# A change to a kernel

A Trainium2 kernel in raw Bass. Each change is traced through the code before it is run; then its result is given, and at the end why.

## The inputs

From the reference program:

~~~python
D_MODEL = 1024
BATCH = 1
SEQ = 512
DEPTH = 2
GLA_HEADS = 4
GLA_DK = 64
GLA_DV = 128
GLA_GATE_RANK = 16
GLA_GATE_TEMP = 16.0
GLA_CHUNK = 64
NSA_HEADS = 8
NSA_KV_GROUPS = 2
NSA_HPG = NSA_HEADS // NSA_KV_GROUPS
NSA_DH = 64
NSA_CMP_BLOCK = 32
NSA_CMP_STRIDE = 16
NSA_CMP_HIDDEN = 128
NSA_SEL_BLOCK = 64
NSA_TOPN = 16
NSA_WINDOW = 512
NSA_QBLOCK = 128
NSA_BRANCHES = 3
SGU_WIDTH = 2 * D_MODEL
SGU_GROUPS = 8
SGU_CHUNK = 128
FFN_HIDDEN = 4 * D_MODEL
NORM_EPS = 1e-6
NEG_BIG = -1e30
POS_BIG = 1e30
EVEN_PROJ_SIZES = (GLA_HEADS * GLA_DK, GLA_HEADS * GLA_DK, GLA_HEADS * GLA_DV, GLA_GATE_RANK, GLA_HEADS * GLA_DV, NSA_HEADS * NSA_DH, NSA_KV_GROUPS * NSA_DH, NSA_KV_GROUPS * NSA_DH, NSA_KV_GROUPS * NSA_DH, NSA_KV_GROUPS * NSA_DH, NSA_KV_GROUPS * NSA_DH, NSA_KV_GROUPS * NSA_DH, NSA_HEADS * NSA_BRANCHES)
EVEN_PROJ_WIDTH = sum(EVEN_PROJ_SIZES)
EVEN_MIX_WIDTH = GLA_HEADS * GLA_DV + NSA_HEADS * NSA_DH
DEPTH_2 = 1
HEAD_DIM = 64
N_HEADS_B = 4
def setup_inputs(seed=0):
    out = dict(first_inputs(seed))
    for name, value in second_inputs(seed + 1).items():
        if name != "x":
            out[name + "_2"] = value
    return out
def setup_inputs(seed=0):
    import zlib
    import numpy as np
    out = dict(_drawn_inputs(seed))
    spreads = {}
    factors = {'nsa_gate_b': 4.701,
     'o_ln_g': 3.8,
     'o_ln_b': 8.0,
     'b_ada_2': 6.216,
     'norm_mix_2': 8.0,
     'norm_ffn_2': 8.0,
     'norm_final_2': 2.781}
    for name, (base, spread) in spreads.items():
        noise = np.random.default_rng([zlib.crc32(name.encode()), seed]).standard_normal(out[name].shape)
        drawn = base * np.exp(spread * noise) if base else spread * noise
        out[name] = jnp.asarray(drawn.astype(out[name].dtype))
    for name, factor in factors.items():
        out[name] = (out[name] * factor).astype(out[name].dtype)
    return out
~~~

## The kernel

This version passes the check below. Parts that the changes do not touch are left out, as marked.

~~~python
from contextlib import ExitStack
import numpy as np
import concourse.bass as bass
from concourse import mybir
F32 = mybir.dt.float32
F32R = mybir.dt.float32r
I32 = mybir.dt.int32
ALU = mybir.AluOpType
ACT = mybir.ActivationFunctionType
AX = mybir.AxisListType
P = 128
SEQ, D = 512, 1024
NT = SEQ // P
DK = D // P
EPS = 1e-6
NEG = -1e30
TILE = 2048
HD = 64
# ... lines 19 to 33 left out
        self.engine, self.semaphore, self.n = engine, semaphore, 0
# ... lines 35 to 46 left out
E_IN = ("small", "gq", "gk", "gv0", "kc", "gv1", "nq0", "nq1", "ks_kw", "vs_vw", "gr0", "gr1")
# ... lines 48 to 64 left out
def program(nc, A, out):
    S, N_TILES, N_UNITS = plan()
    TWO_PIECES = tuple(E_IN.index(name) for name in ("small", "ks_kw", "vs_vw"))
    ctx = ExitStack()
    def loaded(n):
        return 16 * (n // 2 + 1) + 16 * sum(t <= n and t % 2 == n % 2 for t in TWO_PIECES)
# ... lines 71 to 81 left out
    with ctx:
# ... lines 83 to 95 left out
        w_raw = sb("w_raw", [P, 2, TILE])
        w_hi = sb("w_hi", [P, 2, TILE], F32R)
        w_lo = sb("w_lo", [P, 2, TILE], F32R)
# ... lines 99 to 107 left out
        small = sb("small", [P, 64])
# ... lines 109 to 126 left out
        f_row = sb("f_row", [P, SEQ])
        W_, M_, R_, E_, X_, Y_ = 0, 4, 20, 24, 34, 66
# ... lines 129 to 132 left out
        x_hi = place("x_hi", [P, DK, SEQ], X_, F32R)
        x_lo = place("x_lo", [P, DK, SEQ], X_ + 16, F32R)
# ... lines 135 to 162 left out
        t1 = place("t1", [P, 2, SEQ], M_ + 4)
# ... lines 164 to 216 left out
        ps = ctx.enter_context(nc.psum_tensor("ps", [P, 8, 512], F32))
        ps_flat = ps[:, :, :].rearrange("p b c -> p (b c)")
        def sem(name):
            return ctx.enter_context(nc.semaphore(name))
        w_loaded = [sem("w_loaded_even"), sem("w_loaded_odd")]
        w_hi_ready, w_lo_ready = sem("w_hi_ready"), sem("w_lo_ready")
        mm_done, bank_free = sem("mm_done"), sem("bank_free")
# ... lines 224 to 230 left out
        xt_done, x_hi_ready, x_ready = sem("xt_done"), sem("x_hi_ready"), sem("x_ready")
# ... lines 232 to 260 left out
        ws_summed = sem("ws_summed")
        h_ready, gate_used, y_value, y_hi_ready, cmp_loaded, cmp_x_ready, cmp_back = (sem(x) for x in (
            "h_ready", "gate_used", "y_value", "y_hi_ready", "cmp_loaded", "cmp_x_ready", "cmp_back"))
# ... lines 264 to 269 stand in the diff
        w_e, w_eo = rows(A["e_w_in"][0]), rows(A["e_w_out"][0])
        w_f1, w_f2 = [rows(A["ffn_w1"][l]) for l in range(2)], [rows(A["ffn_w2"][l]) for l in range(2)]
        w_o, w_oo = rows(A["o_w_in"][0]), rows(A["o_w_out"][0])
# ... lines 273 to 275 left out
        def by8(t, s):
            return t[:, s, :].rearrange("p (k c) -> p k c", k=8)
# ... lines 278 to 294 left out
        HEADS = {1: "f0_up0", 2: "o_u0", 3: "f1_up0", 4: "s_qk", 5: "g_up0"}
        def x_base(p, a):
            return DK + 2 * DK * (p - 1) + DK * a
        def turned_piece(p, a, k):
            bank_ = 4 * a + (S[HEADS[p]].unit + (0, 1, 0, 1, 2, 3, 2, 3)[k]) % 4
            c = (0, 0, 1, 1, 0, 0, 1, 1)[k] * 256
            return ps[:, bank_, c:c + 256]
# ... lines 302 to 311 left out
        def e_unit(x):
            return {1: (1, 0), 2: (0, 1)}.get(x, divmod(x, 2))
# ... lines 314 to 323 left out
        class Filler:
            def __init__(self):
                self.units = []
                for name, kind in (("s_small", "small"), ("s_qkb", "turned"), ("s_vb", "straight"), ("s_gate", "turned"),
# ... lines 328 to 367 left out
        def _(sp):
            def load(n, slot, pieces):
                if not isinstance(n, int) or n >= 2:
                    sp.wait_ge(w_lo_ready, n - 1)
                for dst, src in pieces:
                    sp.dma_start(dst, src).then_inc(w_loaded[slot], 16)
            def load_cols(name, w, first_col):
                st = S[name]
                def body(i, q, it):
                    s = (st.first + q) % 2
                    load(i + st.first, s, [(by8(w_raw, s), w[:, :, bass.ds(i * 256 + first_col, 256)])])
                tiles(sp, st, body)
            def load_listed(name, w, cols):
                for i, c in enumerate(cols):
                    s = (S[name].first + i) % 2
                    load(S[name].first + i, s, [(by8(w_raw, s), w[:, :, c:c + 256])])
            def load_rows(name, w, first_chunk):
                st = S[name]
                def body(i, q, it):
                    s = (st.first + q) % 2
                    load(i + st.first, s, [(by2(w_raw, s), w[:, bass.ds(i * 2 + first_chunk, 2), :])])
                tiles(sp, st, body)
            def load_pairs(name, w, first_block):
                st = S[name]
                with sp.Fori(0, st.count // 2) as it:
                    for q, col in ((0, first_block * P), (1, DFF + first_block * P)):
                        s = (st.first + q) % 2
                        load(it * 2 + (st.first + q), s, [(by8(w_raw, s), w[:, :, bass.ds(it * 256 + col, 256)])])
# ... lines 396 to 399 left out
            def load_e(i):
                first = {"gq": GQ, "gk": GK, "gv0": GV, "gv1": GV + 256, "kc": KC, "nq0": NQ, "nq1": NQ + 256,
                         "gr0": GR, "gr1": GR + 256}
                two = {"ks_kw": (KS, KW), "vs_vw": (VS, VW)}
                name, s = E_IN[i], i % 2
                if name == "small":
                    load(i, s, [(by8(w_raw, s)[:, :, P:208], w_e[:, :, GLR + RANK - 80:GLR + RANK]),
                                (by8(w_raw, s)[:, :, 208:256], w_e[:, :, NG + NG_COLS - 48:NG + NG_COLS])])
                elif name in two:
                    load(i, s, [(by8(w_raw, s)[:, :, q * P:(q + 1) * P], w_e[:, :, c:c + P])
                                for q, c in enumerate(two[name])])
                else:
                    load(i, s, [(by8(w_raw, s), w_e[:, :, first[name]:first[name] + 256])])
# ... lines 413 to 418 stand in the diff
            row_load(24, 1, 48, A["b_ada_2"][0].rearrange("(k p) -> k p", p=P))
            row_load(72, 1, 16, A["o_ln_g"][0].rearrange("(k p) -> k p", p=P))
            row_load(0, 2, 16, A["o_ln_b"][0].rearrange("(k p) -> k p", p=P))
# ... lines 422 to 428 stand in the diff
                             A["nsa_cmp_w1"][0, x].rearrange("(a q) h -> q a h", q=P)).then_inc(cmp_loaded, 16)
            for i in range(4, len(E_IN)):
                load_e(i)
            for i, chunk in enumerate(E_OUT):
                n = S["e_out"].first + i
                load(n, n % 2, [(by2(w_raw, n % 2), w_eo[:, 2 * chunk:2 * chunk + 2, :])])
# ... lines 435 to 447 left out
            for i in range(S["o_v"].count):
                n, (j, part) = S["o_v"].first + i, divmod(i, 2)
                load(n, n % 2, [(by4(w_raw, n % 2), w_o[:, 4 * part:4 * part + 4, SGU + 512 * j:SGU + 512 * (j + 1)])])
# ... lines 451 to 462 left out
            load(n, n % 2, [(by8(w_raw, n % 2)[:, :, 0:P], w_s2[:, :, FZ:FZ + P])])
# ... lines 464 to 481 left out
        def _(pool):
# ... lines 483 to 495 left out
            nc.gpsimd.memset(small[:, 22:23], EPS)
# ... lines 497 to 499 left out
            chain.link(nc.gpsimd.affine_select(out=gla_mask[:, CH:P], in_=gla_mask[:, CH:P], compare_op=ALU.is_ge,
                                               fill=0.0, base=-CH, pattern=[[0, CH]], channel_multiplier=1))
# ... lines 502 to 510 stand in the diff
                                            base=P * t - (CMP_BLOCK - 1), pattern=[[-CMP_STRIDE, 32]],
                                            channel_multiplier=1)
            nc.gpsimd.memset(keep[:, 0:SEQ:CH], 0.0).then_inc(e_masks, 1)
# ... lines 514 to 520 left out
            def ada_chunk(cc):
# ... lines 522 to 532 left out
                if cc in (2, 5):
# ... lines 534 to 536 left out
                    pool.sem_inc(ada_rows, 1)
# ... lines 538 to 541 left out
                pool.sem_inc(ada_spread, 1)
# ... lines 543 to 562 left out
            pool.sem_inc(ws_summed, 1)
# ... lines 564 to 578 left out
        def _(act):
            chain = Chain(act, act_chain)
            def split_hi(n, slot, arrived, used):
                act.wait_ge(w_loaded[slot], arrived)
                if not isinstance(used, int) or used > 0:
                    act.wait_ge(mm_done, used)
                nc.scalar.activation(w_hi[:, slot, :], w_raw[:, slot, :], ACT.Copy).then_inc(w_hi_ready, 1)
            def split_next(st, i, q, it):
# ... lines 587 to 589 left out
                if isinstance(i, int) and isinstance(it, int):
                    n = st.first + i + 1
                    split_hi(n, n % 2, loaded(n), i * st.per + st.done)
                else:
                    split_hi(i + (st.first + 1), n % 2, it * (loaded(n + 2) - loaded(n)) + loaded(n),
# ... lines 595 to 612 left out
            def root_of(t, e, src, dst):
                c = e % 16
                chain.link(square_m(t, e, src, dst))
                nc.scalar.activation(root[:, c:c + 1], ss[:, c:c + 1], ACT.Sqrt, bias=small[:, 22:23]).then_inc(squares, 1)
            def root_table():
                nc.scalar.activation(root[:, 16:17], small[:, 22:23], ACT.Sqrt)
            def bank_pair(t):
                return ps_flat[:, t * 1024:(t + 1) * 1024]
            def first_hi():
                for k in range(DK):
                    act.wait_ge(xt_done, k + 1)
                    nc.scalar.activation(x_hi[:, k, :], ps[:, k, :], ACT.Copy, scale=col_gain[:, 0, k:k + 1]).then_inc(x_hi_ready, 1)
            def turned_hi(p, a):
                for k in range(DK):
                    src, dst, gain = turned_piece(p, a, k), x_hi[:, k, 256 * a:256 * a + 256], col_gain[:, p, k:k + 1]
                    act.wait_ge(xt_done, x_base(p, a) + (3, 4, 3, 4, 7, 8, 7, 8)[k])
                    if k in (2, 3, 6, 7) or (k >= 2 and p >= 4):
                        act.wait_ge(x_ready, x_base(p, a) + k - 1)
# ... lines 631 to 633 left out
                    elif p >= 4:
# ... lines 635 to 643 left out
            def post(pass_no, e, partial, h_before, p):
# ... lines 645 to 657 left out
                def head_split_hi(i):
                    act.wait_ge(w_loaded[(n + i) % 2], loaded(n + i))
                    nc.scalar.activation(head_hi[p, i][:, :], w_raw[:, (n + i) % 2, :], ACT.Copy).then_inc(w_hi_ready, 1)
# ... lines 661 to 676 left out
                if p < 5:
                    split_hi(n + 2, n % 2, loaded(n + 2), st.done + st.count + 1)
# ... lines 679 to 688 left out
            nc.scalar.activation(small[:, 0:1], h[:, 0, 0:1], ACT.Copy).then_inc(bank_free, 4)
            root_of(0, 0, h[:, 0, :], m[:, 0, :])
            act.wait_ge(x_squares, 1)
            nc.scalar.activation(root[:, 1:2], ss[:, 1:2], ACT.Sqrt, bias=small[:, 22:23]).then_inc(squares, 1)
# ... lines 693 to 695 left out
            chain.link(square_m(3, 3, h[:, 3, 0:D // 2], m[:, 3, 0:D // 2]))
            act.wait_ge(x_squares, 2)
            nc.scalar.activation(root[:, 3:4], ss[:, 3:4], ACT.Sqrt, bias=ss[:, 15:16]).then_inc(squares, 1)
# ... lines 699 to 708 stand in the diff
            N_E = 3
            cload(b_forget[:, :], A["b_forget_2"][0].rearrange("(k o) -> k o", o=1), mod_rows_loaded)
            def take_in(x):
                i, f = e_unit(x)
                name, bank_ = E_IN[i], x % 3
# ... lines 714 to 720 stand in the diff
                elif name == "gq":
                    o = nc.scalar.activation(e_t[:, f, :], src, ACT.Copy, scale=HD ** -0.5)
                elif name == "gk":
                    o = nc.scalar.activation(e_t[:, 2 + f, :], src, ACT.Copy)
                elif name in ("gv0", "gv1"):
                    c = 256 * (name == "gv1")
                    o = nc.scalar.activation(g_v[:, 2 * f:2 * f + 2, c:c + 256], src.rearrange("p (t c) -> p t c", t=2), ACT.Copy)
                elif name == "kc":
                    for g in range(2):
                        lo = ps[g * HD:(g + 1) * HD, bank_, :]
                        nc.scalar.activation(x_c[0:HD, 2 * f + g, :], lo, ACT.Copy)
                        o = nc.scalar.activation(x_c[HD:P, 2 * f + g, 0:SEQ - 1], lo[:, 1:SEQ], ACT.Copy)
                elif name in ("nq0", "nq1"):
                    for z in range(2):
                        r = slice(z * HD, (z + 1) * HD)
                        nc.scalar.activation(nq_s[r, 4 * (name == "nq1") + 2 * f + z, :], ps[r, bank_, :], ACT.Copy,
                                             scale=HD ** -0.5).then_inc(heads_hi, 1)
                    return
                elif name == "ks_kw":
                    if f == 0:
                        act.wait_ge(gla_mm, 2)
                    for g in range(2):
                        r, other = slice(g * HD, (g + 1) * HD), slice((1 - g) * HD, (2 - g) * HD)
                        nc.scalar.activation(key_hi[f][g][r, :], ps[r, bank_, :], ACT.Copy).then_inc(heads_hi, 1)
                        nc.scalar.activation(key_hi[f][g][other, :], ps[r, bank_, :], ACT.Copy).then_inc(heads_hi, 1)
# ... lines 746 to 752 left out
            def gate_logs():
                act.wait_ge(consts_taken, 3)
                for b_ in range(2):
                    act.wait_ge(gla_mm, b_ + 1)
                    chain.link(nc.scalar.activation(cum[:, b_, :], ps[:, 6 + b_, :], ACT.Identity, bias=b_gate[:, b_:b_ + 1]))
                    chain.link(nc.scalar.activation(t1[:, b_, :], cum[:, b_, :], ACT.Abs))
                    chain.link(nc.scalar.activation(t1[:, b_, :], t1[:, b_, :], ACT.Exp, scale=-1.0))
                for b_ in range(2):
                    nc.scalar.activation(t1[:, b_, :], t1[:, b_, :], ACT.Ln, bias=1.0).then_inc(gla_pre, 1)
            def decays():
                for b_ in range(2):
                    act.wait_ge(gla_log, b_ + 1)
                    nc.scalar.activation(chunk_decay[:, b_, :], cum[:, b_, CH - 1:SEQ:CH], ACT.Exp)
                    chain.link(nc.scalar.activation(t1[:, b_, :], cum[:, b_, :], ACT.Exp))
# ... lines 767 to 793 left out
            def ahead_of(x):
# ... lines 795 to 798 left out
                if x == 18:
                    act.wait_ge(gn_mm, 1)
                    nc.scalar.activation(gn_sum[:, :], ps[:, 4, :], ACT.Sqrt, scale=4.0 / P,
                                         bias=small[:, 21:22]).then_inc(gn_ms, 1)
# ... lines 803 to 849 left out
            for x in range(DENSE_E):
                if x == 1:
                    split_hi(2, 0, loaded(2), 1)
                elif x % 2 == 0 and 2 < x < 18:
                    n = x // 2 + 1
                    split_hi(n, n % 2, loaded(n), x)
                ahead_of(x)
                if x == 17:
                    split_hi(10, 0, loaded(10), 18)
# ... lines 859 to 883 left out
            def split_hi_part(n, part):
                if part == 0:
                    act.wait_ge(w_loaded[n % 2], loaded(n))
# ... lines 887 to 889 left out
                if part:
                    o.then_inc(w_hi_ready, 1)
# ... lines 892 to 1110 left out
            for part in range(2):
                st, base, up_base = S[f"g_up{part}"], h2_base(f"g_{part}"), 12 * part
                def turn(i, q, it, st=st, base=base, up_base=up_base, ahead=False):
                    if not ahead:
                        split_next(st, i, q, it)
                    for f in range(2):
# ... lines 1117 to 1121 left out
                        else:
                            act.wait_ge(up_ready, it * 2 + (up_base + f + 1))
                            act.sem_inc(bank_free, 1)
# ... lines 1125 to 1145 left out
            chain.link(nc.scalar.activation(ss[:, 11:12], ss[:, 11:12], ACT.Identity, bias=small[:, 22:23]))
# ... lines 1147 to 1155 left out
        def _(dve):
            chain = Chain(dve, dve_chain)
            def split_lo(n, slot):
                dve.wait_ge(w_hi_ready, n + 1)
                nc.vector.tensor_tensor(w_lo[:, slot, :], w_raw[:, slot, :], w_hi[:, slot, :].bitcast(F32),
                                        ALU.subtract).then_inc(w_lo_ready, 1)
# ... lines 1162 to 1179 left out
            def first_lo():
                for k in range(DK):
                    dve.wait_ge(x_hi_ready, k + 1)
                    nc.vector.scalar_tensor_tensor(x_lo[:, k, :], ps[:, k, :], col_gain[:, 0, k:k + 1],
                                                   x_hi[:, k, :].bitcast(F32), ALU.mult, ALU.subtract).then_inc(x_ready, 1)
            def turned_lo(p, a):
                for k in range(DK):
                    hi, dst = x_hi[:, k, 256 * a:256 * a + 256], x_lo[:, k, 256 * a:256 * a + 256]
                    dve.wait_ge(x_hi_ready, x_base(p, a) + k + 1)
                    if p >= 4 and k % 2:
                        rest = work[:, k // 2 % 2, 256:512]
                        chain.link(nc.vector.scalar_tensor_tensor(rest, turned_piece(p, a, k), col_gain[:, p, k:k + 1],
                                                                  hi.bitcast(F32), ALU.mult, ALU.subtract))
                        o = nc.vector.tensor_scalar(dst, rest, col_bias[:, p - 4, k:k + 1], None, ALU.add)
                    elif p >= 4:
                        o = nc.vector.tensor_tensor(dst, work[:, k // 2 % 2, 0:256], hi.bitcast(F32), ALU.subtract)
                    else:
                        o = nc.vector.scalar_tensor_tensor(dst, turned_piece(p, a, k), col_gain[:, p, k:k + 1],
                                                           hi.bitcast(F32), ALU.mult, ALU.subtract)
                    o.then_inc(x_ready, 1)
            def head_split_lo(p, i):
                n = S[HEADS[p]].first + i
                dve.wait_ge(w_hi_ready, n + 1)
                nc.vector.tensor_tensor(head_lo[p, i][:, :], w_raw[:, n % 2, :], head_hi[p, i][:, :].bitcast(F32),
                                        ALU.subtract).then_inc(w_lo_ready, 1)
            def split_counted(n):
                dve.wait_ge(w_lo_ready, n)
                split_lo(n, n % 2)
# ... lines 1208 to 1211 left out
            def post(pass_no, e, partial, row_no, p):
# ... lines 1213 to 1242 left out
                dve.wait_ge(w_lo_ready, n + 2)
# ... lines 1244 to 1247 left out
            nc.vector.memset(small[:, 16:17], 0.0).then_inc(h2_ready, 2)
            nc.vector.memset(small[:, 17:18], 0.0).then_inc(gate_used, 2)
# ... lines 1250 to 1260 left out
            nc.vector.reciprocal(rstd[:, 2:3], root[:, 2:3]).then_inc(x2_rooted, 1)
            normed(1, 1)
            rooted(3)
# ... lines 1264 to 1274 stand in the diff
                    dve.wait_ge(gla_pre, b_ + 1)
                    chain.link(nc.vector.tensor_scalar(cum[:, b_, :], cum[:, b_, :], 0.0, None, ALU.min))
                    chain.link(nc.vector.tensor_tensor(cum[:, b_, :], cum[:, b_, :], t1[:, b_, :], ALU.subtract))
# ... lines 1278 to 1281 left out
                    nc.vector.tensor_tensor(k_end[:, b_, :].rearrange("p (n c) -> p n c", c=CH),
                                            c3[:, :, CH - 1:CH].broadcast_to([P, 8, CH]), c3,
                                            ALU.subtract).then_inc(gla_log, 1)
            def decayed():
                dve.wait_ge(bank_free, 4 + 6)
                for b_ in range(2):
                    dve.wait_ge(gla_exp, b_ + 1)
                    nc.vector.tensor_tensor(e_t[:, b_, :], e_t[:, b_, :], t1[:, b_, :], ALU.mult)
# ... lines 1290 to 1307 left out
            def next_states(v):
# ... lines 1309 to 1315 left out
                dve.sem_inc(gla_s, 1)
            def cmp_max(w):
                stat = small[:, 32 + 16 * w:48 + 16 * w]
# ... lines 1319 to 1327 left out
                nc.vector.tensor_tensor(flat, flat, stat.unsqueeze(2).broadcast_to([P, 16, 32]),
                                        ALU.subtract).then_inc(cmp_less, 1)
            def cmp_scale(w):
                stat = small[:, 32 + 16 * w:48 + 16 * w]
# ... lines 1332 to 1349 left out
            def heads_low(x):
                bank_ = x % 3
                for z in range(2):
# ... lines 1353 to 1355 left out
                    o = nc.vector.scalar_tensor_tensor(nq_s[other, hd, :], ps[r, bank_, :], HD ** -0.5,
                                                       nq_s[r, hd, :].bitcast(F32), ALU.mult, ALU.subtract)
                o.then_inc(bank_free, 1)
            def keys_low(x):
                bank_, f = x % 3, x - 16
                for g in range(2):
                    r, other = slice(g * HD, (g + 1) * HD), slice((1 - g) * HD, (2 - g) * HD)
                    dve.wait_ge(heads_hi, 8 + 4 * f + 2 * g + 2)
                    for dst in (r, other):
                        o = nc.vector.tensor_tensor(key_lo[f][g][dst, :], ps[r, bank_, :],
                                                    key_hi[f][g][r, :].bitcast(F32), ALU.subtract)
# ... lines 1367 to 1435 left out
            def n_take(pair):
# ... lines 1437 to 1441 left out
                nc.vector.tensor_tensor(lo, src, hi.bitcast(F32), ALU.subtract).then_inc(n_taken, 1)
# ... lines 1443 to 1449 left out
            def gla_part(hd):
                dve.wait_ge(gla_hi_ready, hd + 1)
                nc.vector.tensor_tensor(gla_lo[:, hd, :], o_gla[:, hd, :], gla_hi[:, hd, :].bitcast(F32),
                                        ALU.subtract).then_inc(gla_ready, 1)
            def split_lo_part(n, part):
                dve.wait_ge(w_hi_ready, n + 1)
                c = slice(part * TILE // 2, (part + 1) * TILE // 2)
                o = nc.vector.tensor_tensor(w_lo[:, n % 2, c], w_raw[:, n % 2, c], w_hi[:, n % 2, c].bitcast(F32), ALU.subtract)
                if part:
                    o.then_inc(w_lo_ready, 1)
# ... lines 1460 to 1489 left out
            def mlp_up(l, part):
                st = S[f"f{l}_up{part}"]
                columns = ada_taken_at.get((l, part), {})
                for i in range(st.count):
                    if part or i > 1:
                        split_next(st, i, i)
                    for f in range(2):
# ... lines 1497 to 1499 left out
                        blk = slice(i * 2 + f, i * 2 + f + 1)
                        r = work[:, f:f + 1, :]
                        chain.link(nc.vector.tensor_tensor(r, r, r, ALU.mult))
                        two_parts(h2_hi[:, blk, :], h2_lo[:, blk, :], r).then_inc(h2_ready, 1)
# ... lines 1504 to 1516 left out
            def mlp_layer(l, first_pass, e):
# ... lines 1518 to 1521 left out
                for t in range(2):
                    add_sum(first_pass + 1, t)
                    dve.wait_ge(m_added, m_adds[first_pass + 1] + t + 1)
                    dve.sem_inc(acc_free, 1)
# ... lines 1526 to 1538 left out
            def y_part(f):
                dve.wait_ge(y_hi_ready, f + 1)
                nc.vector.tensor_tensor(y_lo[:, :, f * P:(f + 1) * P], work[:, f % 2, :].rearrange("p (n c) -> p n c", c=P),
                                        y_hi[:, f, :].bitcast(F32).rearrange("p (n c) -> p n c", c=P),
                                        ALU.subtract).then_inc(y_ready, 1)
# ... lines 1544 to 1562 left out
            for i in range(st.count):
                split_next(st, i, i)
                if i == 0:
                    for t in range(NT):
                        chain.link(nc.vector.bn_aggr(mv[:, t, :], bn[:, t, :, :]))
                        dve.sem_inc(ln_stat, 1)
                    for t in range(NT):
                        dve.wait_ge(ln_rstd, t + 1)
                        nc.vector.tensor_scalar(v_ln[:, t, :], v_ln[:, t, :], mv[:, t, 0:1], mv[:, t, 1:2],
                                                ALU.subtract, ALU.mult).then_inc(ln_done, 1)
# ... lines 1573 to 1650 left out
            def take_pair(pair):
                dil_, it, t, half = S_UNITS[2 * pair]
                blk, toks = (it if dil_ else 2 + it), slice(t * P, (t + 1) * P)
# ... lines 1654 to 1662 left out
                nc.vector.tensor_tensor(lo, src, hi.bitcast(F32), ALU.subtract).then_inc(a_taken, 1)
            def forget_logits():
                j = filler.finished(0)[0]
                dve.wait_ge(f_part, 1)
                nc.vector.tensor_tensor(f_row[0:4, :], ps[0:4, 6 + j % 2, :], f_tmp[0:4, :], ALU.add).then_inc(bank_free, 1)
            def forget_sum():
# ... lines 1669 to 1677 left out
                nc.vector.tensor_tensor(f_two[32:36, :], fa, f_two[0:4, :].bitcast(F32), ALU.subtract).then_inc(f_made, 1)
# ... lines 1679 to 1681 left out
            def forget_rest():
                n = S["s_small"].first
                hi, lo = by8(w_hi, n % 2), by8(w_lo, n % 2)
                dve.wait_ge(w_lo_ready, n)
                dve.wait_ge(w_hi_ready, n + 1)
                chain.link(nc.vector.tensor_tensor(lo[:, :, 0:4], by8(w_raw, n % 2)[:, :, 0:4], hi[:, :, 0:4].bitcast(F32),
                                                   ALU.subtract))
                nc.vector.tensor_copy(hi[:, :, 32:36], lo[:, :, 0:4].bitcast(F32)).then_inc(w_lo_ready, 1)
            def split_half(n, part):
                if part == 0:
                    dve.wait_ge(w_hi_ready, n + 1)
                c = slice(part * TILE // 2, (part + 1) * TILE // 2)
                o = nc.vector.tensor_tensor(w_lo[:, n % 2, c], w_raw[:, n % 2, c], w_hi[:, n % 2, c].bitcast(F32), ALU.subtract)
                if part:
                    o.then_inc(w_lo_ready, 1)
# ... lines 1697 to 1743 left out
            dve.sem_inc(bank_free, DK)
# ... lines 1745 to 1748 left out
            def mg_part(f):
                dve.wait_ge(y_hi_ready, 16 + f + 1)
                nc.vector.tensor_tensor(mg_lo[:, f, :], gate_of(f), mg_hi[:, f, :].bitcast(F32),
                                        ALU.subtract).then_inc(mg_ready, 1)
# ... lines 1753 to 1775 left out
            def swiglu_pair(st, part, it, ahead):
                for q in range(2):
# ... lines 1778 to 1781 left out
                    for f in range(2):
                        blk, w_ = bass.ds(it * 2 + f, 1), work[:, f:f + 1, :]
# ... lines 1784 to 1788 left out
                        two_parts(h2_hi[:, blk, :], h2_lo[:, blk, :], w_).then_inc(h2_ready, 1)
# ... lines 1790 to 1844 left out
        def _(pe):
# ... lines 1846 to 1871 left out
            def head_tile(p, st, i, a, first, between=None):
                n, toks, base = st.first + i, slice(256 * a, 256 * a + 256), x_base(p, a)
                hi, lo = head_by8(head_hi, p, i), head_by8(head_lo, p, i)
                pe.wait_ge(w_hi_ready, n + 1)
                if first:
                    if a == 0:
                        pe.wait_ge(bank_free, st.unit + 2 * i + 2)
                    pe.wait_ge(w_lo_ready, n + 1)
                    begun = 0 if a else 3
                    for k, f in ([(k, f) for f in range(2) for k in range(begun)] +
                                 [(k, f) for k in range(begun, DK) for f in range(2)]):
                        pe.wait_ge(x_ready, base + max(k + 1, begun + f if begun else 1))
# ... lines 1884 to 1889 left out
                for f in range(2):
                    dst, blk = ps[:, (st.unit + 2 * i + f) % 4, toks], slice(f * P, (f + 1) * P)
                    if a == 0:
                        pe.wait_ge(bank_free, st.unit + 2 * i + f + 1)
                    for k in range(DK):
                        nc.tensor.matmul(dst, hi[:, k, blk], x_hi[:, k, toks], start=(k == 0), stop=False)
                        nc.tensor.matmul(dst, hi[:, k, blk], x_lo[:, k, toks], start=False, stop=False)
                if between is not None:
                    between()
                pe.wait_ge(w_lo_ready, n + 1)
                for f in range(2):
                    dst, blk = ps[:, (st.unit + 2 * i + f) % 4, toks], slice(f * P, (f + 1) * P)
                    for k in range(DK):
                        o = nc.tensor.matmul(dst, lo[:, k, blk], x_hi[:, k, toks], start=False, stop=(k == DK - 1))
                    if a:
                        o.then_inc(mm_done, 1)
            def turned_tile(st, i, source=None, q=None, after=None):
                s = (st.first + (i if q is None else q)) % 2
                pe.wait_ge(w_lo_ready, i + (st.first + 1))
                hi, lo = by8(w_hi, s), by8(w_lo, s)
                for f in range(2):
                    b_ = (st.unit + 2 * (i if q is None else q) + f) % 4
                    pe.wait_ge(bank_free, i * 2 + (st.unit + f + 1))
                    blk = slice(f * P, (f + 1) * P)
                    for k in range(DK):
                        if source is not None and f == 0:
                            pe.wait_ge(x_ready, DK * source + k + 1)
                        o = mm3(ps[:, b_, :], hi[:, k, blk], lo[:, k, blk], x_hi[:, k, :], x_lo[:, k, :],
# ... lines 1918 to 1928 left out
            def straight_tile(st, i, q):
                s = (st.first + q) % 2
                pe.wait_ge(w_lo_ready, i + (st.first + 1))
                hi, lo = by8(w_hi, s), by8(w_lo, s)
                for t in range(NT):
# ... lines 1934 to 1936 left out
                    for k in range(DK):
                        toks = slice(t * P, (t + 1) * P)
                        o = mm3(ps[:, b_, (t % 2) * 256:(t % 2) * 256 + 256], x_hi[:, k, toks], x_lo[:, k, toks],
# ... lines 1940 to 1942 left out
            def wide_tile(st, i):
                s, (j, part) = (st.first + i) % 2, divmod(i, 2)
                pe.wait_ge(w_lo_ready, st.first + i + 1)
                hi, lo = by4(w_hi, s), by4(w_lo, s)
                for t in range(NT):
# ... lines 1948 to 1950 left out
                    for q in range(4):
                        k = 4 * part + q
                        o = mm3(ps[:, (st.unit + t) % 4, :], x_hi[:, k, toks], x_lo[:, k, toks], hi[:, q, :], lo[:, q, :],
# ... lines 1954 to 1992 left out
            def summed(name, pass_no, a_hi, a_lo, ready=None, base=0, by_token=False, before=None, order=(2, 3, 0, 1)):
                st = S[name]
                def part(i, t):
                    pe.wait_ge(w_lo_ready, st.first + i + 1)
# ... lines 1997 to 2000 left out
                    hi, lo = by2(w_hi, s), by2(w_lo, s)
                    for half in range(2):
                        for kk in range(2):
                            k, cols = i * 2 + kk, slice(half * 512, half * 512 + 512)
                            lo_part = a_lo[:, t, k * P:(k + 1) * P] if by_token else a_lo[:, k, toks]
                            o = mm3(ps[:, 2 * t + half, :], a_hi[:, k, toks], lo_part, hi[:, kk, cols], lo[:, kk, cols],
                                    i == 0 and kk == 0 and (t < 2 or name not in CONTINUED),
                                    i == st.count - 1 and kk == 1 and (t < 2 or name not in GOES_ON))
# ... lines 2009 to 2036 left out
                    nc.tensor.transpose(ps[:, 2 + which, 0:count], const_rows[0:count, which, :],
                                        ident[0:count, 0:count]).then_inc(consts_turned, 1)
# ... lines 2039 to 2047 stand in the diff
                if name == "small" and f == 1:
                    pe.wait_ge(bank_free, 4 + 1)
                    for t in range(NT):
                        o = nc.tensor.transpose(ps[:, bank_, t * 32:(t + 1) * 32], f_row[96:128, t * P:(t + 1) * P],
                                                ident[96:128, 96:128])
                elif name in ("gv0", "gv1", "vs_vw"):
                    for t in (2 * f, 2 * f + 1):
                        for k in range(DK):
                            toks = slice(t * P, (t + 1) * P)
                            o = mm3(ps[:, bank_, (t % 2) * 256:(t % 2) * 256 + 256], x_hi[:, k, toks], x_lo[:, k, toks],
                                    hi[:, k, :], lo[:, k, :], k == 0, k == DK - 1)
# ... lines 2059 to 2082 stand in the diff
                pe.wait_ge(bank_free, 4 + 1)
                for b_ in range(2):
                    nc.tensor.matmul(ps[:, 6 + b_, :], w_gate[HD:HD + RANK, b_ * P:(b_ + 1) * P], f_row[HD:HD + RANK, :],
# ... lines 2086 to 2194 left out
            def in_the_middle(x):
                if x == 15:
                    cmp_scores(0)
# ... lines 2198 to 2207 stand in the diff
                if 7 <= x < 15:
                    scores_gla(x - 7)
                if 9 <= x < 17:
# ... lines 2211 to 2229 left out
            def n_scores(u):
# ... lines 2231 to 2234 left out
                elif u:
# ... lines 2236 to 2268 left out
            def fill_r(x, k):
                i, f = divmod(x, 2)
                if k == 0:
                    pe.wait_ge(w_lo_ready, i + 1)
# ... lines 2273 to 2275 left out
                hi, lo, blk = by8(w_hi, i % 2), by8(w_lo, i % 2), slice(f * P, (f + 1) * P)
                o = mm3(ps[:, 7, :], hi[:, k, blk], lo[:, k, blk], x_hi[:, k, :], x_lo[:, k, :], k == 0, k == DK - 1)
# ... lines 2278 to 2285 left out
            def e_part(i, t):
                st = S["e_out"]
                pe.wait_ge(w_lo_ready, st.first + i + 1)
                s, toks = (st.first + i) % 2, slice(t * P, (t + 1) * P)
                hi, lo = by2(w_hi, s), by2(w_lo, s)
                src_hi, src_lo = (gla_hi, gla_lo) if E_OUT[i] < 2 else (nsa_hi, nsa_lo)
                for half in range(2):
                    for kk in range(2):
                        k, cols_ = (2 * E_OUT[i] + kk) % 4, slice(half * 512, half * 512 + 512)
                        o = mm3(ps[:, 2 * t + half, :], src_hi[:, k, toks], src_lo[:, k, toks], hi[:, kk, cols_], lo[:, kk, cols_],
                                i == 0 and kk == 0, i == 3 and kk == 1)
# ... lines 2297 to 2309 left out
            pe.wait_ge(w_lo_ready, S["e_out"].first + 1)
# ... lines 2311 to 2345 left out
            def after_unit(i, f):
                for y in mixed_after.get(4 + 2 * i + f, ()):
# ... lines 2348 to 2350 left out
            for i in range(st.count):
                wide_tile(st, i)
                if i == 1:
                    pe.wait_ge(x_ready, x_base(3, 0))
# ... lines 2355 to 2368 left out
            def far_unit(x):
                st, (i, f) = S["s_va"], divmod(x + 2, 2)
                s = (st.first + i) % 2
                if f == 0:
                    pe.wait_ge(w_lo_ready, st.first + i + 1)
                pe.wait_ge(bank_free, st.unit + 2 * i + f + 1)
                hi, lo, blk = by8(w_hi, s), by8(w_lo, s), slice(f * P, (f + 1) * P)
# ... lines 2376 to 2466 left out
            def fill(j, k):
                name, kind, i, f = filler.units[j]
                n = S[name].first + i
                s, bank_ = n % 2, 6 + j % 2
                if k == 0:
                    pe.wait_ge(w_lo_ready, n + 1)
# ... lines 2473 to 2482 left out
                elif kind == "straight":
                    for part in range(2):
                        t, kk = 2 * f + k // 4, 2 * (k % 4) + part
# ... lines 2486 to 2491 left out
                else:
                    blk = slice(f * P, (f + 1) * P)
# ... lines 2494 to 2553 left out
            for name, first in (("s_upb", 2),):
                st = S[name]
                s = st.first % 2
                pe.wait_ge(w_lo_ready, st.first + 1)
# ... lines 2558 to 2590 left out
~~~

## The check

Each version is built for the chip and then run in the instruction-level simulator with its race detector on. The run must end, and the outputs must be finite and agree with the reference within bounds. A version can fail by a data race, a semaphore race, a deadlock, NaN or inf, wrong values, a read of memory that it has not written, or a refusal by the build. The simulator fills memory that was never written with NaN and refuses most reads of bytes that still belong to an earlier tile.

## Change 1, to the kernel above

~~~diff
--- before.py
+++ after.py
@@ -264,6 +264,8 @@
         final_done, stored = sem("final_done"), sem("stored")
         tail_gained, tail_rstd = sem("tail_gained"), sem("tail_rstd")
         x2_rooted, x2_scaled = sem("x2_rooted"), sem("x2_scaled")
+        w1_hi_half, w1_lo_half = sem("w1_hi_half"), sem("w1_lo_half")
+        small_moved, small_added = sem("small_moved"), sem("small_added")
         last_first, last_second = sem("last_first"), sem("last_second")
         def rows(w):
             return w.rearrange("(k p) c -> p k c", p=P)
@@ -413,6 +415,7 @@
             def row_load(first, which, count, src):
                 sp.dma_start(const_rows[first:first + count, which, :], src, allow_slow_non_contiguous=True).then_inc(consts_loaded, 16)
             load_e(0)
+            load_e(1)
             row_load(0, 1, 8, A["norm_mix_2"][0].rearrange("(k p) -> k p", p=P))
             row_load(8, 1, 8, A["norm_ffn_2"][0].rearrange("(k p) -> k p", p=P))
             row_load(16, 1, 8, A["c_2"][0].rearrange("(k p) -> k p", p=P))
@@ -422,7 +425,7 @@
             row_load(16, 2, 2, A["gla_b_gate"][0].rearrange("(k p) -> k p", p=P))
             row_load(18, 2, 4, A["gla_norm"][0])
             row_load(22, 2, 32, A["nsa_cmp_pos"][0].rearrange("x (a b) d -> (x a) (b d)", b=2))
-            for i in range(1, 4):
+            for i in range(2, 4):
                 load_e(i)
             for x in range(2):
                 sp.dma_start(cmp_w1[x][:, :, :],
@@ -502,9 +505,6 @@
             nc.gpsimd.memset(am[:, :, :, :], 0.0)
             nc.gpsimd.memset(cmp_hid[:, :, :], 0.0)
             nc.gpsimd.memset(small[:, 21:22], 4.0 * EPS)
-            pool.wait_ge(w_hi_ready, 1)
-            used = [by8(w_, 0)[:, :, P:2 * P] for w_ in (w_lo, w_raw, w_hi)]
-            nc.gpsimd.tensor_tensor(used[0], used[1], used[2].bitcast(F32), ALU.subtract).then_inc(w_lo_ready, 1)
             for t in range(NT):
                 for tile_, fill in ((cmp_add, NEG), (cmp_one, 0.0)):
                     nc.gpsimd.affine_select(out=tile_[:, t, :], in_=tile_[:, t, :], compare_op=ALU.is_ge, fill=fill,
@@ -699,10 +699,11 @@
             act.wait_ge(x2_rooted, 1)
             nc.scalar.activation(m[:, 2, :], h[:, 2, :], ACT.Copy, scale=rstd[:, 2:3]).then_inc(x2_scaled, 1)
             act.wait_ge(w_loaded[0], loaded(0))
-            nc.scalar.activation(by8(w_hi, 0)[:, :, P:2 * P], by8(w_raw, 0)[:, :, P:2 * P], ACT.Copy).then_inc(w_hi_ready, 1)
+            nc.scalar.activation(by8(w_hi, 0)[:, :, P + HD:2 * P], by8(w_raw, 0)[:, :, P + HD:2 * P], ACT.Copy).then_inc(w_hi_ready, 1)
             act.wait_ge(consts_taken, 1)
             first_hi()
-            split_hi(1, 1, loaded(1), 0)
+            act.wait_ge(w_loaded[1], loaded(1))
+            nc.scalar.activation(by8(w_hi, 1)[:, :, P:2 * P], by8(w_raw, 1)[:, :, P:2 * P], ACT.Copy).then_inc(w_hi_ready, 1)
             cload(w_gate[HD:HD + RANK, :], A["gla_w_gate"][0], e_loaded)
             cload(gate_rows[:, :], A["nsa_gate_b"][0].partition_broadcast(P), e_loaded)
             cload(cmp_w2[:, :, :], A["nsa_cmp_w2"][0].rearrange("x h d -> h x d"), e_loaded)
@@ -714,7 +715,10 @@
                 src = ps[:, bank_, :]
                 act.wait_ge(mm_done, x + 1)
                 if name == "small" and f == 0:
-                    o = nc.scalar.activation(f_row[HD:P, :], src[HD:P, :], ACT.Copy)
+                    nc.scalar.activation(t1[HD:P, 0, :], src[0:HD, :], ACT.Copy).then_inc(small_moved, 1)
+                    act.wait_ge(small_added, 1)
+                    act.sem_inc(bank_free, 1)
+                    return
                 elif name == "small":
                     turned_gates = src[:, 0:NT * 32].rearrange("p (t c) -> p t c", t=NT)
                     o = nc.scalar.activation(branch_gate[:, :, :], turned_gates[:, :, 32 - NG_COLS:32], ACT.Copy)
@@ -1264,11 +1268,24 @@
             for half in range(2):
                 cols_ = slice(half * D // 2, (half + 1) * D // 2)
                 nc.vector.tensor_scalar(m[:, 3, cols_], h[:, 3, cols_], rstd[:, 3:4], None, ALU.mult).then_inc(xs_ready, 1)
+            dve.wait_ge(w_loaded[1], loaded(1))
+            nc.vector.tensor_copy(by8(w_hi, 1)[:, :, 0:P], by8(w_raw, 1)[:, :, 0:P]).then_inc(w1_hi_half, 1)
+            dve.wait_ge(w_hi_ready, 1)
+            small_hi, small_raw = by8(w_hi, 0)[:, :, P + HD:2 * P], by8(w_raw, 0)[:, :, P + HD:2 * P]
+            nc.vector.tensor_tensor(by8(w_hi, 0)[:, :, P:P + HD], small_raw, small_hi.bitcast(F32), ALU.subtract).then_inc(w_lo_ready, 1)
             first_lo()
+            dve.wait_ge(w1_hi_half, 1)
+            for f in range(2):
+                if f:
+                    dve.wait_ge(w_hi_ready, 2)
+                blk = slice(f * P, (f + 1) * P)
+                nc.vector.tensor_tensor(by8(w_lo, 1)[:, :, blk], by8(w_raw, 1)[:, :, blk], by8(w_hi, 1)[:, :, blk].bitcast(F32),
+                                        ALU.subtract).then_inc((w1_lo_half, w_lo_ready)[f], 1)
+            dve.wait_ge(small_moved, 1)
+            nc.vector.tensor_tensor(f_row[HD:P, :], ps[HD:P, 0, :], t1[HD:P, 0, :], ALU.add).then_inc(small_added, 1)
             for which, (first, count) in ((1, (32, 88)), (2, (120, 54))):
                 dve.wait_ge(consts_turned, which + 1)
                 nc.vector.tensor_copy(cols[:, first:first + count], ps[:, 2 + which, 0:count]).then_inc(consts_taken, 1)
-            split_counted(1)
             def gate_sums():
                 dve.wait_ge(e_masks, 1)
                 for b_ in range(2):
@@ -2039,9 +2056,7 @@
             def dense(x, middle):
                 i, f = e_unit(x)
                 name, s, bank_ = E_IN[i], i % 2, x % 3
-                if f == 0 and x < 2:
-                    pe.wait_ge(w_hi_ready, i + 1)
-                elif f == 0:
+                if f == 0 or x == 3:
                     pe.wait_ge(w_lo_ready, i + 1)
                 pe.wait_ge(bank_free, x + 2)
                 hi, lo = by8(w_hi, s), by8(w_lo, s)
@@ -2059,24 +2074,28 @@
                         if t % 2 == 0:
                             middle(x)
                 else:
-                    blk = slice(f * P, (f + 1) * P) if name != "small" else slice(P, 2 * P)
-                    behind = {0: 3, 1: DK}.get(x)
-                    for k in range(DK + behind if x < 2 else 0):
-                        if k < DK:
-                            if x == 0:
-                                pe.wait_ge(x_ready, k + 1)
-                            nc.tensor.matmul(ps[:, bank_, :], hi[:, k, blk], x_hi[:, k, :], start=(k == 0), stop=False)
-                            nc.tensor.matmul(ps[:, bank_, :], hi[:, k, blk], x_lo[:, k, :], start=False, stop=False)
-                        if k == behind:
-                            pe.wait_ge(w_lo_ready, i + 1)
-                        if k >= behind:
-                            kk = k - behind
-                            o = nc.tensor.matmul(ps[:, bank_, :], lo[:, kk, blk], x_hi[:, kk, :], start=False, stop=(kk == DK - 1))
-                    for k in range(DK if x >= 2 else 0):
+                    blk = slice(f * P, (f + 1) * P)
+                    for k in range(DK):
                         o = mm3(ps[:, bank_, :], hi[:, k, blk], lo[:, k, blk], x_hi[:, k, :], x_lo[:, k, :],
                                 k == 0, k == DK - 1)
                         if k == 3:
                             middle(x)
+                o.then_inc(mm_done, 1)
+            def first_two():
+                small_hi, gq_hi, gq_lo = by8(w_hi, 0), by8(w_hi, 1), by8(w_lo, 1)
+                pe.wait_ge(w_lo_ready, 1)
+                pe.wait_ge(w1_hi_half, 1)
+                for k in range(DK):
+                    pe.wait_ge(x_ready, k + 1)
+                    nc.tensor.matmul(ps[:, 0, :], small_hi[:, k, P:2 * P], x_hi[:, k, :], start=(k == 0), stop=False)
+                    o = nc.tensor.matmul(ps[:, 0, :], small_hi[:, k, P:2 * P], x_lo[:, k, :], start=False, stop=(k == DK - 1))
+                    if k == DK - 1:
+                        o.then_inc(mm_done, 1)
+                    nc.tensor.matmul(ps[:, 1, :], gq_hi[:, k, 0:P], x_hi[:, k, :], start=(k == 0), stop=False)
+                    nc.tensor.matmul(ps[:, 1, :], gq_hi[:, k, 0:P], x_lo[:, k, :], start=False, stop=False)
+                pe.wait_ge(w1_lo_half, 1)
+                for k in range(DK):
+                    o = nc.tensor.matmul(ps[:, 1, :], gq_lo[:, k, 0:P], x_hi[:, k, :], start=False, stop=(k == DK - 1))
                 o.then_inc(mm_done, 1)
             def gate_scores():
                 pe.wait_ge(e_loaded, 16 * 3)
@@ -2198,10 +2217,12 @@
                 if x == 16:
                     cmp_products(1)
             for x in range(DENSE_E):
-                dense(x, in_the_middle)
                 if x == 0:
+                    first_two()
+                elif x > 1:
+                    dense(x, in_the_middle)
+                if x == 1:
                     later_consts()
-                if x == 1:
                     gate_scores()
                 if 8 <= x < 16:
                     ds_gla(x - 8)
~~~

### Trace

**Step 1. The hunks in order.**
- Semaphores: adds `w1_hi_half`, `w1_lo_half`, `small_moved`, `small_added`.
- SP queue: `load_e(1)` (gq, raw slot 1) moves ahead of the row loads; the later loop becomes `range(2, 4)`.
- Pool: the low split of "small" and its `w_hi_ready` wait go.
- ACT weights: "small" is split only over columns P+64 to 2P; gq only over columns P to 2P, without `split_hi`.
- ACT `take_in(0)`: PSUM bank 0 rows 0:64 go to `t1[64:128, 0]`, then a wait on `small_added` and `bank_free` +1.
- DVE: copies gq's first half into `w_hi` slot 1, writes the low part of "small" into `w_hi` slot 0 columns P to P+64, makes gq's low halves after `first_lo`, adds `f_row`, and drops `split_counted(1)`.
- PE `dense`: x = 0 and 1 leave; x = 3 now also waits on `w_lo_ready`.
- PE `first_two`: interleaves banks 0 and 1 over k.
- PE loop: `later_consts()` moves behind both units.

**Step 2. Do the "small" columns still mean the same?** The load puts the 80 columns ending at `GLR + RANK` in 128:208, and 48 gate columns in 208:256. Output row r is column 128+r, so the rank rows are 64:80 and the gates are in 104:128. Only rows 64:128 were ever copied to `f_row`. Now stationary columns 128:192 hold low parts and 192:256 high parts, both multiplied by x_hi and x_lo. Rows 0:64 plus rows 64:128 give the full product, with low times low in addition. The arithmetic is sound.

**Step 3. Are the added operands legal?** The ACT copy moves PSUM partitions 0:64 to SBUF partitions 64:128, a shift by whole quadrants, as the `key_hi[...][other, :]` copies also make. The DVE add has one PSUM input and one SBUF input, both starting at partition 64. The Trainium skill's PSUM page limits VectorE to one PSUM tensor input, and this add stays within that. All PSUM accesses are fp32.

**Step 4. Who writes the weights before the reads?** DVE waits `w_loaded[1]` at `loaded(1)` = 16·1 + 0 = 16, then copies gq columns 0:128 and increments `w1_hi_half`. ACT waits `loaded(0)` = 16 + 16 = 32, the two pieces, and raises `w_hi_ready` to 1. DVE waits for that 1 before the low part, then raises `w_lo_ready` to 1. PE waits `w_lo_ready` ≥ 1 and `w1_hi_half` ≥ 1, so its columns are written. Unit x = 3 needs gq columns 128:256: it waits `w_lo_ready` ≥ 2, which follows DVE's wait on `w_hi_ready` ≥ 2. Every weight read has a writer ahead of it.

**Step 5. Can the slots be reused too early?** The load of n = 2 waits `w_lo_ready` ≥ 1. Both readers of raw slot 0 have finished by then: the ACT split before `w_hi_ready` 1, and DVE's subtraction with the increment itself. `split_hi(2, 0, loaded(2), 1)` waits `mm_done` ≥ 1, raised by the last "small" matmul. Raw slot 1's next load, n = 3, waits `w_lo_ready` ≥ 2. That closes on both slots.

**Step 6. Is there a cycle?** `first_two` needs `x_ready` up to 8 from `first_lo`. In the lines that the diff adds, DVE reaches `first_lo` after waits on SP and ACT alone. ACT raises `w_hi_ready` to 1 before `first_hi` and to 2 after it. `small_moved` needs `mm_done` 1, and `small_added` needs only DVE to arrive there. DVE's wait for `consts_turned` comes after the add, and PE does `later_consts()` after `first_two`, which needs none of those. No cycle shows in the printed lines; ACT's left-out `ahead_of` lines are not judged.

**Step 7. `f_row`, `t1` and bank 0's release.** `t1` lies at `M_ + 4`; its bytes are reached only after `mm_done` 1, thus after all the x transposes, on which `first_hi` depended. `gate_scores` waits `bank_free` ≥ 5, which is 4 plus the increment after `small_added`, so `f_row` is complete. Unit x = 3 reuses bank 0 after `bank_free` ≥ 5, behind both readers.

**Step 8. What do banks 0 and 1 hold when `first_two` begins?** `first_hi` reads `ps[:, k, :]` into x_hi chunk k after `xt_done` k+1. `first_lo` reads the same `ps[:, k, :]` after `x_hi_ready` k+1 and then increments `x_ready`. So bank k holds the transposed chunk k until `x_ready` ≥ k+1. The removed code wrote bank 0 for x = 0 after `x_ready` ≥ 1, and reached bank 1 only after x = 0's loop had waited `x_ready` ≥ 8.

**Step 9. `first_two`, by hand.** At k = 0: `pe.wait_ge(x_ready, k + 1)` is a wait for 1. Two matmuls write bank 0, whose chunk has been read. Then `nc.tensor.matmul(ps[:, 1, :], gq_hi[:, k, 0:P], x_hi[:, k, :], start=(k == 0), stop=False)` writes bank 1. DVE's read of bank 1 is `first_lo` at k = 1, which raises `x_ready` to 2. Nothing has waited for 2.

Could another wait cover it? `w_lo_ready` ≥ 1 and `w1_hi_half` ≥ 1 both come from DVE instructions before `first_lo`. The `bank_free` waits were dropped; they asked for 2 and 3, already met by the initial increment of 4, and would not have covered it either. `x_ready` 1 is raised by DVE's k = 0 instruction, which precedes the k = 1 read. The k = 1 read is therefore unordered with the k = 0 write of bank 1. The wait for 2 comes only at the next trip, after that write was issued.

ACT's read for x_hi chunk 1 is likewise unordered: it raises `x_hi_ready` to 2, which PE has waited for neither itself nor through `x_ready` 2. The skill's PSUM page says a TensorE write and a VectorE or ScalarE access in one bank and quadrant at the same time collide and corrupt the read. If the write comes first, chunk 1 of x_lo is formed from gq's partial product.

**Step 10. The middle and last trips.** At k = 1 the wait for 2 is in place, so bank 1 is safe from there on; k = 7 waits for 8. The low pass waits `w1_lo_half`. The fault is the single trip k = 0 into bank 1.

**Step 11. Weighing.** Weights, counts, slot reuse and the split sum close. The write of bank 1 at k = 0 has no order against DVE's read of transposed chunk 1, and PE is released by exactly the increment that also lets DVE go on to that read, so an overlap is to be expected. Wrong values would follow from the same fault, but the race detector should meet the conflict first. The forecast is a data race on PSUM bank 1.

Verdict before the run: it fails with a data race (chance of passing: 4 in 100).

### Result

The version failed with a data race.

~~~text
PsumBankConflict: PSUM bank conflict (core 0): PE WRITE(ps) and the earlier Activation READ(ps) both use PSUM bank 1, partitions 0-31, and nothing orders them: the earlier instruction is Activation instruction #14 and engine PE is only synchronized with Activation instructions through #13.
Prior Instruction I-1256 : ACT Activation wait:S[xt_done]>=2 out=[dt.float32r@x_hi_set+512:[[4096, 128], [1, 512]]] in=[dt.float32@ps_set+512:[[4096, 128], [1, 512]], 0, dt.float32@cols_set+1:[[174, 128], [1, 1]], 0] func=ActivationFunctionType.Copy  update:S[x_hi_ready]++1
Current Instruction I-6161 :  PE Matmult out=[dt.float32@ps_set+512:[[4096, 128], [1, 512]]] in=[dt.float32r@x_hi_set:[[4096, 128], [1, 512]], dt.float32r@w_hi_set+2048:[[4096, 128], [1, 128]]] start_tensor_calc=True stop_tensor_calc=False tile_size=(128, 128) tile_position=(0, 0) 
~~~

## Trying a fix

Step 9 found this fault: I-6161 is the k = 0 gq write at `ps_set+512`, bank 1; I-1256 is `first_hi`'s chunk 1 read, Activation #14, with PE synchronized only through #13. Trip 0 must wait for `x_ready` 2, which covers both readers.

~~~diff
--- before.py
+++ after.py
@@ -2087,5 +2087,5 @@
                 pe.wait_ge(w1_hi_half, 1)
                 for k in range(DK):
-                    pe.wait_ge(x_ready, k + 1)
+                    pe.wait_ge(x_ready, max(k + 1, 2))
                     nc.tensor.matmul(ps[:, 0, :], small_hi[:, k, P:2 * P], x_hi[:, k, :], start=(k == 0), stop=False)
                     o = nc.tensor.matmul(ps[:, 0, :], small_hi[:, k, P:2 * P], x_lo[:, k, :], start=False, stop=(k == DK - 1))
~~~

`x_ready` 2 follows DVE's read of chunk 1, which itself waited for `x_hi_ready` 2, so both readers of bank 1 precede the first gq write. `first_lo` reaches 2 without PE's matmuls, so no cycle or changed count arises. The remaining risk is a fault hidden behind this one, chiefly the early use of `t1` or a left-out line that relied on the old order; the printed waits close. Chance of passing: 85 in 100.

The patched version passed the check.

The run confirms the cause and the patch; it did not test the hunks one by one, and the patched version was not run on a chip. The patch cures the fault and keeps the interleaving. It gives up one overlap: "Trip 0 must wait for `x_ready` 2" holds for the bank 1 write alone, since bank 0's first two matmuls need 1. A wait for `x_ready` 2 placed between the bank 0 and the bank 1 matmuls of trip 0 would order the same write and keep that overlap (not run).

## Why change 1 failed

A PSUM bank may be overwritten only once every reader of its old contents is ordered before the write; here that rests on `first_hi` and `first_lo` reading the transposes in place. Before the change, unit x = 0 waited for all eight `x_ready` steps before unit x = 1 touched bank 1. By the PSUM page of the Trainium skill, an overlap raises `PSUM_COLLISION`. A chip is exposed as well (not run).

The trace in hindsight. The forecast was right, and step 9 decided it. It put DVE's read first; the message names ACT's read, which the same step also gave as unordered.

Step 11 is false in "the increment that also lets DVE go on to that read": DVE's k = 1 read waits for `x_hi_ready` 2, raised by ACT, not for `x_ready` 1.

Step 6 left `ahead_of` open, and its "after waits on SP and ACT alone" is shown only for the two waits that the diff adds before `first_lo`: the DVE lines ahead of them are partly left out. Step 7 judged `t1` without the printed placement of its neighbours. The patched version keeps the new split, the `t1` move and the semaphores, so the simulator accepts those there.

To carry over. When a change moves PSUM writes earlier, as by interleaving over k two accumulations that ran one after the other, check for each bank that its first write is ordered after every read of what the bank held before. Here bank k holds chunk k, so a wait for `x_ready` k + 1 frees only banks 0 to k.
